# A change to a kernel

A Trainium2 kernel in Tile. Each change is traced through the code before it is run; then its result is given, and at the end why.

## The inputs

From the reference program:

~~~python
D_MODEL = 1024
BATCH = 1
SEQ = 512
DEPTH = 2
GRID_W = 64
CTX_LEN = 256
D_FF = 4 * D_MODEL
N_MOD = 6
MLA_HEADS = 8
QK_NOPE = 64
QK_ROPE = 32
QK_DIM = QK_NOPE + QK_ROPE
V_DIM = 64
MLA_WIDTH = MLA_HEADS * V_DIM
Q_LORA = 256
KV_LORA = 128
AXIS_DIM = QK_ROPE // 2
ROPE_THETA = 10000.0
Q_BLOCK = 128
SM_SCALE = 1.0 / math.sqrt(QK_DIM)
CONF_WIDTH = 256
CONF_K = 31
SC_WIDTH = 256
SC_K = 3
MIX_WIDTH = MLA_WIDTH + CONF_WIDTH + SC_WIDTH
Q_END = Q_LORA
KV_START = Q_END
KV_END = KV_START + KV_LORA
ROPE_END = KV_END + QK_ROPE
CONF_END = ROPE_END + 2 * CONF_WIDTH
IN_WIDTH = CONF_END + 3 * SC_WIDTH
EPS = 1e-6
DEPTH_2 = 1
HEAD_DIM = 64
ROPE_DIMS = HEAD_DIM // 4
ROPE_THETA_2 = 500000.0
NORM_EPS = 1e-6
NEG_INF = -1e30
NSA_HEADS = 8
NSA_KV_GROUPS = 2
NSA_Q_PER_KV = NSA_HEADS // NSA_KV_GROUPS
CMP_BLOCK = 32
CMP_STRIDE = 16
CMP_HIDDEN = 256
SLC_BLOCK = 64
SLC_TOPN = 16
FORCE_SCORE = 1e3
WIN = 512
NSA_QBLOCK = 64
DIL_PATTERNS = ((128, 1), (512, 4), (2048, 16))
def setup_inputs(seed=0):
    out = dict(first_inputs(seed))
    for name, value in second_inputs(seed + 1).items():
        if name != "x":
            out[name + "_2"] = value
    return out
def setup_inputs(seed=0):
    import zlib
    import numpy as np
    out = dict(_drawn_inputs(seed))
    spreads = {}
    factors = {'g_q': 4.124,
     'conf_dw_b': 3.534,
     'conf_ln_b': 4.733,
     'norm1_g_2': 4.546,
     'nsa_q_norm_2': 8.0,
     'nsa_k_norm_2': 8.0,
     'cmp_pe_k_2': 6.522,
     'dil_q_norm_2': 8.0,
     'dil_k_norm_2': 8.0,
     'cmp_pe_v_2': 6.922,
     'norm2_g_2': 8.0}
    for name, (base, spread) in spreads.items():
        noise = np.random.default_rng([zlib.crc32(name.encode()), seed]).standard_normal(out[name].shape)
        drawn = base * np.exp(spread * noise) if base else spread * noise
        out[name] = __import__('jax').numpy.asarray(drawn.astype(out[name].dtype))
    for name, factor in factors.items():
        out[name] = (out[name] * factor).astype(out[name].dtype)
    return out
~~~

## The kernel

This version passes the check below. Parts that the changes do not touch are left out, as marked.

~~~python
import numpy as np
import concourse.bass as bass
import concourse.tile as tile
from concourse import mybir
F32 = mybir.dt.float32
F32R = mybir.dt.float32r
BF16 = mybir.dt.bfloat16
AF = mybir.ActivationFunctionType
OP = mybir.AluOpType
AX = mybir.AxisListType
PSUM = bass.MemoryType.PSUM
D, S, SC, T = 1024, 512, 256, 768
# ... lines 13 to 17 left out
VSIZES = (("g_pre_mix", 8), ("g_post_mix", 8), ("g_pre_mlp", 8), ("g_post_mlp", 8), ("b_mod", 48),
          ("g_q", 2), ("g_kv", 1), ("conf_dw_b", 2), ("conf_ln_g", 2), ("conf_ln_b", 2), ("g_branch", 8),
          ("conf_dw_w", 62), ("sc_dw_w", 6))
VOFF = {}
# ... lines 22 to 25 left out
        _o += _c
for _n, _c in (("c", 16), ("norm1_g_2", 8), ("norm2_g_2", 8), ("hn", 10), ("pe", 32)):
    VOFF[_n] = (_o, _c)
    _o += _c
NV = _o
NG = 36
ALL = [(0, 512), (512, 768)]
LAT = [(256, 512), (512, 768)]
NRAW = 3
NWH = 3
NG2 = 32
GATE_AT = {"p": 1, ("c", 0): 1, ("c", 2): 1} | {("n",) + x: 1 for x in ((0, 1), (0, 3), (1, 2), (2, 0), (2, 3), (3, 2))} | {("d", jp, qb): 1 for jp in range(2) for qb in range(4) if jp + qb < 4}
# ... lines 38 to 43 stand in the diff
TBW = 16
NTB = S // TBW
DIL_ORDER = (9, 8, 11, 10, 13, 12, 15, 14, 17, 16, 19, 18)
GATE_ORDER = tuple(20 + 2 * d + i for i in range(2) for d in range(8))
# ... lines 48 to 51 left out
def tiles_of(w):
    k, n = w.shape
# ... lines 54 to 56 left out
def axial_tables():
# ... lines 58 to 64 left out
    c = np.ones((32, T), f)
# ... lines 66 to 68 left out
    tq = np.concatenate([np.ones((64, T), f), c, s], 0)
    tk = np.concatenate([c, s, np.zeros((64, T), f)], 0)
    return tq, tk
def pack(inp):
# ... lines 73 to 77 left out
    for l in range(2):
        for n, c in VSIZES:
            a = i[n][l]
            if n in ("conf_dw_w", "sc_dw_w"):
                vec.append(a.T.reshape(2, 128, -1).transpose(1, 0, 2).reshape(128, -1))
            else:
                vec.append(cols(a))
    vec.append(np.stack([cols(i["c"][0]), cols(i["c_ctx"])], -1).reshape(128, 16))
    vec.append(cols(i["norm1_g_2"]))
    vec.append(cols(i["norm2_g_2"]))
    hn = [i["nsa_q_norm_2"][None], i["nsa_k_norm_2"], i["dil_q_norm_2"], i["dil_k_norm_2"]]
    vec.append(np.tile(np.concatenate(hn, 0).T, (2, 1)))
    for n in ("cmp_pe_k_2", "cmp_pe_v_2"):
        vec.append(i[n].reshape(2, 16, 64).transpose(0, 2, 1).reshape(128, 16))
# ... lines 92 to 117 left out
    tq, tk = axial_tables()
    o["tq"], o["tk"] = tq, tk
# ... lines 120 to 131 left out
def rope2_tables(pos):
# ... lines 133 to 136 left out
    c = np.ones((64, n), f)
# ... lines 138 to 141 left out
def pack2(i, o):
# ... lines 143 to 147 left out
    mg = w[:, 3608:5656]
# ... lines 149 to 155 left out
    for d in range(8):
        sec += [mg[:, d * 128:d * 128 + 128], mg[:, 1024 + d * 128:1152 + d * 128]]
# ... lines 158 to 199 left out
class K:
    def __init__(self, tc, a, out):
# ... lines 202 to 205 left out
        self.wp = self.es.enter_context(tc.tile_pool(name="wp", bufs=3))
        self.s1 = self.es.enter_context(__import__("contextlib").ExitStack())
        self.sp = self.s1.enter_context(tc.tile_pool(name="sp", bufs=2))
        self.n = 0
        self.alt = False
    def nm(self, s):
        self.n += 1
        return f"{s}_{self.n}"
    def acc(self):
        return self.ps.tile([128, 1024], F32, tag="a", name=self.nm("a"), bufs=2)
    def acc1(self):
        return self.ps.tile([128, 512], F32, tag="b", name=self.nm("b"), bufs=4)
    def t(self, tag, shape, dt=F32, bufs=None, pool=None):
        if pool is None and 512 < shape[-1] <= T:
            return self.sp.tile([128, T], dt, tag="g", name=self.nm(tag), bufs=NG)[:, :shape[-1]]
        return (pool or self.sp).tile(shape, dt, tag=tag, name=self.nm(tag), bufs=bufs)
    def split(self, raw, shape):
        nc = self.nc
        hi = self.t("wh", shape, F32R, NWH, self.wp)
        lo = self.t("wl", shape, F32R, NWH, self.wp)
        nc.scalar.copy(hi, raw)
        nc.vector.tensor_tensor(lo, raw, hi, op=OP.subtract)
        return hi, lo
    def wunit(self, ap, shape=(128, 8, 128)):
        raw = self.t("raw", list(shape), F32, NRAW, self.wp)
        self.nc.sync.dma_start(out=raw, in_=ap)
        return self.split(raw, list(shape))
    def take(self, key, hold=False):
        if not self.ready:
            self.ready.append((self.plan[0][0], self.plan.popleft()[1]()))
# ... lines 236 to 238 left out
        while self.plan and len(self.ready) + self.held + (not hold) < NWH:
            self.ready.append((self.plan[0][0], self.plan.popleft()[1]()))
        return w
    def plan_layer(self, l):
        a = self.a
        r = [(("win", l, j), a["win"][l, j]) for j in WIN_ORDER]
        r += [(("wv", l), a["wvb"][l], (128, 512)), (("wk", l), a["wkb"][l])]
        r += [(("wq", l, i), a["wqb"][l, i]) for i in range(2)]
# ... lines 247 to 253 stand in the diff
        nc = self.nc
        for xi, wi in ((0, 0), (1, 0), (0, 1)):
            for o, xx in zip(outs, x):
                nc.tensor.matmul(o, w[wi], xx[xi], start=start and xi == 0 and wi == 0, stop=stop and wi == 1)
    def rstd(self, mean_ps, n):
        nc = self.nc
        v = self.t("rs_v", [128, T])[:, :n]
        y = self.t("rs_y", [128, T])[:, :n]
        nc.scalar.activation(y, mean_ps, AF.Abs_reciprocal_sqrt, bias=self.eps)
        nc.scalar.activation(v, y, AF.Square)
        nc.vector.scalar_tensor_tensor(v, mean_ps, EPS, v, op0=OP.add, op1=OP.mult)
        nc.vector.scalar_tensor_tensor(y, v, 3.0, y, op0=OP.subtract, op1=OP.mult)
        return y
    def ones_mean(self, src, n, dim):
        p = self.acc1() if n <= 512 else self.acc()
        o = self.ones[dim]
        for a in range(0, n, 512):
            b = min(a + 512, n)
            self.nc.tensor.matmul(p[:, a:b], o, src[:, a:b], start=True, stop=True)
        return p[:, :n]
    def sumsq(self, chunks, n):
        acc = None
# ... lines 276 to 284 stand in the diff
        nc.vector.tensor_tensor(acc, acc, s, op=OP.add)
        return acc
    def setup(self):
# ... lines 288 to 293 left out
        nc.gpsimd.dma_start(out=cst, in_=a["cst"])
        self.eye = cst[:, 0:128]
        self.msel = cst[:, 256:258]
        self.sel = cp.tile([128, 128], F32R, name="sel")
        nc.vector.tensor_copy(self.sel, cst[:, 128:256])
        self.tq = self.sp.tile([128, T], F32, name="tq")
        self.ones = {}
        for d in (1024, 512, 256, 128):
            o = cp.tile([128, 128], F32, name=f"ones{d}")
            nc.gpsimd.memset(o, 1.0 / d)
            self.ones[d] = o
# ... lines 305 to 310 left out
        o, _ = VOFF["c"]
# ... lines 312 to 314 left out
    def load_xc(self):
        self.xc = []
        for i in range(0, 8, 3):
            t = self.t("xc", [128, T])
            for k in range(i, min(i + 3, 8)):
                c = t[:, (k - i) * SC:(k - i) * SC + SC]
                self.nc.sync.dma_start(out=c, in_=self.a["cT"][k])
                self.xc.append(c)
    def xa(self, k, c0, c1):
        return self.xc[k][:, c0:c1] if c1 <= SC else self.x[k][:, c0 - SC:c1 - SC]
    def pipe(self, tasks):
        live, now = [], 0
        end = object()
        def go(g):
            n = next(g, end)
            if n is not end:
                live.append((now + n, g))
        for t in tasks:
# ... lines 333 to 335 left out
            if g is not None:
                go(g)
            for _, x in due:
                go(x)
        while live:
            now = min(d for d, _ in live)
            due, live[:] = [x for x in live if x[0] <= now], [x for x in live if x[0] > now]
            for _, x in due:
                go(x)
    def adv(self, n=1000):
        while n and self.bg:
            if next(self.bg[0], self) is self:
                self.bg.popleft()
                return
            n -= 1
    def g(self, l, name):
        o, c = VOFF[(l, name)] if l is not None else VOFF[name]
        return self.vecn[:, o:o + c]
    def v(self, l, name):
        o, c = VOFF[(l, name)] if l is not None else VOFF[name]
        return self.vec[:, o:o + c]
    def mod_load(self, l, g, tags=(("mraw", T, 3),) * 3):
        r = []
        k = 0
        for tag, w, bufs in tags:
            n = min(w // 256, 8 - k)
            w = self.t(tag, [128, w], bufs=bufs, pool=self.sp if bufs else None)[:, :256 * n].rearrange("p (k n) -> p k n", n=256)
# ... lines 363 to 366 left out
    def mod_group(self, l, g, ws):
        nc = self.nc
        p = self.acc1()
# ... lines 370 to 378 left out
        nc.vector.tensor_reduce(m, q.rearrange("p (c j r) -> p c r j", c=2, j=4)[:, :, 0:2, :], axis=AX.X, op=OP.add)
        b = self.v(l, "b_mod")[:, 2 * g:2 * g + 2]
        nc.vector.tensor_tensor(m, m, b[:, :, None].to_broadcast([128, 2, 2]), op=OP.add)
# ... lines 382 to 387 left out
    def tick(self, upto=1000):
        if self.fq and self.nfq < upto:
            self.nfq += 1
            self.fq.popleft()()
    def mod_fold(self, l, j, gname, plus_one, k0, k1):
        r = self.cp.tile([128, k1 - k0, 2], F32, name=self.nm("mf"))
        g = self.g(l, gname)[:, k0:k1, None].to_broadcast([128, k1 - k0, 2])
        m = self.mod[l][:, 8 * j + k0:8 * j + k1, :]
        if plus_one:
            self.nc.vector.scalar_tensor_tensor(r, m, 1.0, g, op0=OP.add, op1=OP.mult)
# ... lines 398 to 407 left out
    def pieces(self, r):
        return [(s, max(r[0], a), min(r[1], b)) for s, a, b in ((1, 0, SC), (0, SC, T)) if r[0] < b and r[1] > a]
    def prenorm(self, l, j, gname, mean, hs, rg):
        nc = self.nc
        x0, x1 = rg
        r = self.rstd(mean, x1 - x0)
        sh = self.mod[l][:, 8 * j:8 * j + 8, :]
        for k in range(8):
            gs = self.fold(l, j + 1, gname, True, k)
            t = self.t("pn_t", [128, T])
            for s, a, b in self.pieces(rg):
                hi, lo = hs[k][0][:, a:b], hs[k][1][:, a:b]
                u = t[:, a - x0:b - x0]
                nc.vector.scalar_tensor_tensor(u, self.xa(k, a, b), gs[:, s:s + 1], r[:, a - x0:b - x0], op0=OP.mult, op1=OP.mult)
                nc.scalar.activation(hi, u, AF.Identity, bias=sh[:, k, s:s + 1])
                nc.vector.scalar_tensor_tensor(lo, u, sh[:, k, s:s + 1], hi, op0=OP.add, op1=OP.subtract)
            yield
    def chain(self, l, j, gname, Y, ssq, nxt, hs, rg):
        nc = self.nc
        x0, x1 = rg
        w = x1 - x0
        r = self.rstd(self.ones_mean(ssq, w, 1024), w)
        mean = None
        for k in range(8):
            t = self.t("pn_t", [128, T])[:, :w]
            mg = self.fold(l, j, gname, False, k)
            nc.vector.tensor_tensor(t, Y[k][:, x0:x1], r, op=OP.mult)
            for s, a, b in self.pieces(rg):
                x = self.xa(k, a, b)
                nc.vector.scalar_tensor_tensor(x, t[:, a - x0:b - x0], mg[:, s:s + 1], x, op0=OP.mult, op1=OP.add)
            mean = self.meansq_x(mean, k, rg)
            yield
        if nxt:
            yield from self.prenorm(*nxt, mean, hs, rg)
        else:
            self.mean[rg] = mean
    def meansq_x(self, p, k, rg):
        nc = self.nc
# ... lines 446 to 457 stand in the diff
        self.alt = not self.alt
        if self.alt:
            p = self.acc()
            outs = [p[:, 512 * i:512 * i + x1 - x0] for i, (x0, x1) in enumerate(R)]
        else:
            outs = [self.acc1()[:, :x1 - x0] for x0, x1 in R]
        nk = len(hs)
        for n, k in enumerate(ks or range(nk)):
            self.mm3(outs, (w[0][:, k, :], w[1][:, k, :]),
                     [(hs[k][0][:, x0:x1], hs[k][1][:, x0:x1]) for x0, x1 in R], n == 0, n == nk - 1)
        return outs
    def unit(self, u, hs, R):
        for p, (x0, x1) in zip(self.lin(None, hs, R, self.take(u[0])), R):
            u[1](p, x0, x1)
    def stagger(self, units, hs, stages, n, upto):
        ws = []
        for i, u in enumerate(units):
            ws.append(self.take(u[0], i + 1 < len(units)))
        for i, stage in enumerate(stages):
            for j, rg in stage:
                units[j][1](self.lin(None, hs, [rg], ws[j])[0], *rg)
                self.adv(n)
                self.tick(upto)
            if i + 1 < len(stages):
                self.adv()
        self.held -= len(units) - 1
    def start(self, units, hs):
        rg = ALL[0]
        ws = [self.take(u[0], i < 2) for i, u in enumerate(units)]
        self.feed(0)
        p = self.acc()
        ps = [p[:, :512], p[:, 512:], self.acc()[:, :512]]
        for i in range(4):
# ... lines 491 to 494 left out
            else:
                mean = None
                for k in range(8):
                    mean = self.meansq_x(mean, k, ALL[1])
                self.bg.append(self.prenorm(0, 0, "g_pre_mix", mean, hs, ALL[1]))
# ... lines 500 to 502 left out
            if i == 3:
                self.adv()
        for u, p in zip(units, ps):
            u[1](p, *rg)
# ... lines 507 to 509 left out
    def to_hilo(self, src, n, dst=None):
        hi, lo = dst or (self.t("hi", [128, T], F32R)[:, :n], self.t("lo", [128, T], F32R)[:, :n])
# ... lines 512 to 514 left out
    def normed_hilo(self, c, r, g, n, dst=None):
        t = self.t("pn_t", [128, T])[:, :n]
        self.nc.vector.scalar_tensor_tensor(t, c, g, r, op0=OP.mult, op1=OP.mult)
        return self.to_hilo(t, n, dst)
    def layer(self, l, hs):
        nc, a = self.nc, self.a
        last = l == 1
        RS = LAT if last else ALL
        R = [(SC, T)] if last else ALL
        c0 = R[0][0]
        n = T - c0
        C = slice(c0, T)
        streams = [p for rg in R for p in ([(0, SC, T)] if last else [(1, 0, SC), (0, SC, T)])][:1 if last else 2]
        gb = self.g(l, "g_branch")
        ms = [None] * 8
        U, CV, sgs = [], [], {}
        wc = self.v(l, "conf_dw_w")
        bc = self.v(l, "conf_dw_b")
        def conf_g(j):
            sg = sgs[j] = self.t("sg", [128, T])
            return ("win", l, 4 + 2 * j), lambda p, x0, x1: nc.scalar.activation(sg[:, x0:x1], p, AF.Sigmoid)
        def conf_a(j):
            u = self.t("cu", [128, T + 60], bufs=2)
            for e in (slice(0, 15), slice(SC + 15, SC + 45), slice(T + 45, T + 60)):
                nc.gpsimd.memset(u[:, e], 0.0)
            U.append(u)
            CV.append(self.t("cv", [128, T]))
# ... lines 542 to 548 left out
        def conv(m):
            for tap, j in todo[:m]:
                wt = wc[:, j * 31 + tap:j * 31 + tap + 1]
                for s, x0, x1 in streams:
                    o0 = tap + (0 if s else 30)
                    src = U[j][:, x0 + o0:x1 + o0]
                    if tap == 0:
                        nc.vector.tensor_scalar(CV[j][:, x0:x1], src, wt, bc[:, j:j + 1], op0=OP.mult, op1=OP.add)
                    else:
                        nc.vector.scalar_tensor_tensor(CV[j][:, x0:x1], src, wt, CV[j][:, x0:x1], op0=OP.mult, op1=OP.add)
            del todo[:m]
        def conf_norm():
            conv(62)
            for x0, x1 in R:
                p = self.acc1()[:, :x1 - x0]
                for j in range(2):
                    nc.tensor.matmul(p, self.ones[256], CV[j][:, x0:x1], start=j == 0, stop=j == 1)
                for j in range(2):
                    nc.vector.tensor_tensor(CV[j][:, x0:x1], CV[j][:, x0:x1], p, op=OP.subtract)
            sq = self.sumsq([c[:, C] for c in CV], n)
            yield CN_Y
            r = self.rstd(self.ones_mean(sq, n, 256), n)
            for j in range(2):
                nc.vector.tensor_tensor(CV[j][:, C], CV[j][:, C], r, op=OP.mult)
                nc.scalar.activation(CV[j][:, C], CV[j][:, C], AF.Silu, scale=self.g(l, "conf_ln_g")[:, j:j + 1],
                                     bias=self.v(l, "conf_ln_b")[:, j:j + 1])
            sq = self.sumsq([c[:, C] for c in CV], n)
            yield CN_Y
            branch_norm(CV, sq, 4)
        def branch_norm(src, sq, k0):
            r = self.rstd(self.ones_mean(sq, n, 256), n)
            for k in range(2):
                ms[k0 + k] = self.hbuf()
                self.normed_hilo(src[k][:, C], r, gb[:, k0 + k:k0 + k + 1], n, [m[:, C] for m in ms[k0 + k]])
        SCV = []
        ws = self.v(l, "sc_dw_w")
        def sc_c(j):
            cg = sgs[j] = self.t("sg", [128, T])
            self.unit((("win", l, 8 + 3 * j), lambda p, x0, x1: nc.scalar.copy(cg[:, x0:x1], p)), hs, R)
            conv(NCONV)
        def sc_h(j):
            cg = sgs.pop(j)
            u = self.t("su", [128, T + 4], bufs=1)
            for e in (slice(0, 1), slice(SC + 1, SC + 3), slice(T + 3, T + 4)):
                nc.gpsimd.memset(u[:, e], 0.0)
            def out(p, x0, x1):
                for s, b, e in self.pieces((x0, x1)):
                    o = 1 if s else 3
                    nc.vector.tensor_tensor(u[:, b + o:e + o], p[:, b - x0:e - x0], cg[:, b:e], op=OP.mult)
            self.unit((("win", l, 9 + 3 * j), out), hs, R)
            cv = self.t("scv", [128, T])
            for tap in range(3):
                wt = ws[:, j * 3 + tap:j * 3 + tap + 1]
                for s, x0, x1 in streams:
# ... lines 603 to 606 left out
                    else:
                        nc.vector.scalar_tensor_tensor(cv[:, x0:x1], src, wt, cv[:, x0:x1], op0=OP.mult, op1=OP.add)
            SCV.append(cv)
            conv(NCONV // 2)
        def sc_b(j):
            cv = SCV[j]
            self.unit((("win", l, 10 + 3 * j), lambda p, x0, x1: nc.vector.tensor_tensor(cv[:, x0:x1], p, cv[:, x0:x1], op=OP.mult)), hs, R)
            conv(NCONV)
        def sc_norm():
            sq = self.sumsq([c[:, C] for c in SCV], n)
            yield 2
            branch_norm(SCV, sq, 6)
        ckv, qh, KT, QT, V = [], [], [], {}, []
        kv = {}
        def kv_u():
            z = kv["z"] = self.t("zkv", [128, T])
            return ("win", l, 0), lambda p, x0, x1: nc.scalar.copy(z[:, x0:x1], p)
        def kr_u():
            tk = self.t("tk", [128, T])
            self.late = lambda: nc.gpsimd.dma_start(out=tk, in_=a["tk"])
            if last:
                self.late()
            t = kv["r"] = self.t("zkv", [128, T])
            return ("win", l, 1), lambda p, x0, x1: nc.vector.tensor_tensor(t[:, x0:x1], p, tk[:, x0:x1], op=OP.mult)
        def kv_norm():
            sq = self.sumsq_add(None, kv["z"], T)
            yield 1
            r = self.rstd(self.ones_mean(sq, T, 128), T)
            ckv.extend(self.normed_hilo(kv["z"], r, self.g(l, "g_kv"), T))
        def kr_rows():
            kr = self.to_hilo(kv["r"], T)
            yield 1
            for i in range(4):
                KT.append((self.t("kh", [128, T], F32R), self.t("kl", [128, T], F32R)))
            for x0, x1 in ALL:
                p = self.acc1()[:, :x1 - x0]
# ... lines 643 to 651 left out
        def q_unit(j):
            z = self.t("zq", [128, T])
            self.unit((("win", l, 2 + j), lambda p, x0, x1: nc.scalar.copy(z[:, x0:x1], p)), hs, R)
            zq.append(z[:, C])
            conv(NCONV)
            if j == 1:
                sq = self.sumsq(zq, n)
                yield 1
                r = self.rstd(self.ones_mean(sq, n, 256), n)
                gq = self.g(l, "g_q")
                for i in range(2):
                    b = self.hbuf()
                    self.normed_hilo(zq[i], r, gq[:, i:i + 1], n, [x[:, C] for x in b])
                    qh.append(b)
        wt = {}
        def v_load():
            wt["v"] = self.take(("wv", l))
            if not last:
                nc.gpsimd.dma_start(out=self.tq, in_=a["tq"])
            for _ in range(4):
                V.append(self.t("V", [128, T]).rearrange("p (c v) -> p c v", c=6))
        def v_unit(c):
            p = self.acc1()
            cs = slice(c * 128, c * 128 + 128)
# ... lines 676 to 678 left out
        def k_head(h):
# ... lines 680 to 685 left out
            for x0, x1 in ALL:
                p = self.acc1()[:, :x1 - x0]
# ... lines 688 to 690 left out
        def q_head(h):
# ... lines 692 to 694 left out
            t = self.t("pn_t", [128, T])
            for x0, x1 in R:
                p = self.acc1()[:, :x1 - x0]
# ... lines 698 to 700 left out
                nc.vector.tensor_tensor(t[:, x0:x1], p, self.tq[:, x0:x1], op=OP.mult)
# ... lines 702 to 706 left out
        def att(i, c):
            nk = SC if c < 2 else T
            nkb = nk // 128
            if c < 2:
                pss = self.acc1().rearrange("p (e k) -> p e k", e=2)
                ps = [pss[:, e] for e in range(2)]
            else:
                ps = [self.acc()[:, :T] for e in range(2)]
            qsl = slice(c * 128, c * 128 + 128)
            Ps = []
            for e in range(2):
# ... lines 718 to 728 left out
                Ps.append(P)
            yield 5
            PT = []
            blocks = [(e, kc) for e in range(2) for kc in range(nkb)]
            for b0 in range(0, len(blocks), 4):
                p = self.acc1()
                for j, (e, kc) in enumerate(blocks[b0:b0 + 4]):
                    nc.tensor.transpose(p[:, j * 128:j * 128 + 128], Ps[e][:, kc * 128:kc * 128 + 128], self.eye)
                dst = self.t("PTq", [128, 512], bufs=6)
                nc.scalar.copy(dst, p)
                PT += [dst[:, j * 128:j * 128 + 128] for j in range(4)]
            yield 1
            if c % 2 == 0:
                po[i, c // 2] = self.acc1()[:, :256]
# ... lines 743 to 752 left out
            for rg in RS:
                if c * 128 + 128 == rg[1]:
                    sqa[rg] = self.sumsq_add(sqa.get(rg), ATT[i][:, rg[0]:rg[1]], rg[1] - rg[0])
        def att_norm(rg):
            x0, x1 = rg
            r = self.rstd(self.ones_mean(sqa[rg], x1 - x0, 512), x1 - x0)
            for k in range(4):
                if ms[k] is None:
                    ms[k] = self.hbuf()
                self.normed_hilo(ATT[k][:, x0:x1], r, gb[:, k:k + 1], x1 - x0, [m[:, x0:x1] for m in ms[k]])
        Y, sq = [], {}
        def wo_unit(i, k):
            rg = RS[i]
            x0, x1 = rg
            if i == 0:
                Y.append(self.t("y", [128, T]))
            p = self.lin(None, ms, [rg], self.take(("wo", l, i, k)), [4, 5, 6, 7, 0, 1, 2, 3])
            nc.scalar.copy(Y[k][:, x0:x1], p[0])
            sq[rg] = self.sumsq_add(sq.get(rg), Y[k][:, x0:x1], x1 - x0)
        def post(rg):
            self.bg.append(self.chain(l, 2, "g_post_mix", Y, sq[rg], (l, 3, "g_pre_mlp"), ms, rg))
# ... lines 774 to 786 stand in the diff
        for j in range(2):
            tasks += [L(sc_c, j), L(sc_h, j), tick, L(sc_b, j), tick]
        tasks += [v_load] + [L(v_unit, c) for c in range(6)]
        tasks += [L(k_head, 0), L(q_head, 0), L(k_head, 1), L(q_head, 1)]
        side = {(0, 3): sc_norm, CN_P: conf_norm, (3, 5): L(att_norm, RS[0])}
        for i in range(4):
            proj = [L(f, 2 * i + 2 + e) for e in range(2) for f in (k_head, q_head)] if i < 3 else [nop] * 4
            for c in range(2, 6) if last else range(6):
                tasks += [L(att, i, c), proj[c - 2] if c > 1 else nop, L(conv, NCA), side.get((i, c), tick)]
        tasks += [nop, nop, nop, nop]
        tasks += [L(wo_unit, 0, k) for k in range(4)]
# ... lines 798 to 813 stand in the diff
        def w1_unit(u):
            hl = self.hbuf()
            def out(p, x0, x1):
                t = self.t("pn_t", [128, T])
# ... lines 818 to 820 left out
            hid.append(hl)
            return ("w1", l, u), out
        for g in range(8):
# ... lines 824 to 837 stand in the diff
                        d = 2 * dd + e
                        p = self.lin(None, hid, RR, (w[0][:, e::2, :], w[1][:, e::2, :]))
                        for q, rg in zip(p, RR):
                            x0, x1 = rg
                            y = Y2[d][:, x0:x1]
                            if g == 0:
                                nc.scalar.copy(y, q)
# ... lines 845 to 858 stand in the diff
    def g2(self, tag="g2", w=S, dt=F32):
        return self.p2.tile([128, S], dt, tag="g2", name=self.nm(tag), bufs=self.ng2)[:, :w]
    def hilo2(self, src, w=S):
        hi, lo = self.g2("hi", w, F32R), self.g2("lo", w, F32R)
# ... lines 863 to 865 left out
    def rstd2(self, mean_ps, n):
        nc = self.nc
        v, y = self.g2("rv", n), self.g2("ry", n)
        nc.scalar.activation(y, mean_ps, AF.Abs_reciprocal_sqrt, bias=self.eps)
        nc.scalar.activation(v, y, AF.Square)
        nc.vector.scalar_tensor_tensor(v, mean_ps, EPS, v, op0=OP.add, op1=OP.mult)
        nc.vector.scalar_tensor_tensor(y, v, 3.0, y, op0=OP.subtract, op1=OP.mult)
        return y
    def norm2(self, gname, X, mean):
        nc = self.nc
        g = self.g(None, gname)
        hs = [[self.hp.tile([128, S], F32R, tag="hs", name=self.nm("hs"), bufs=16) for _ in range(2)] for _ in range(8)]
        for (x0, x1), m in mean.items():
# ... lines 879 to 886 left out
    def lin2(self, ap, hs, shape=(128, 8, 128)):
        w = self.wunit(ap, shape)
        p = self.acc1()
# ... lines 890 to 900 left out
    def stackk(self, z):
        r = [self.g2("zd") for _ in range(2)]
# ... lines 903 to 918 left out
    def lin2k(self, key, hs, wide=False):
        w = self.take(key)
        p = self.acc()[:, :S] if wide else self.acc1()
# ... lines 922 to 925 left out
    def block2(self):
        nc, a = self.nc, self.a
        X = self.x
        L = lambda f, *x: lambda: f(*x)
# ... lines 930 to 933 left out
        hs = self.norm2("norm1_g_2", X, {(x0 - SC, x1 - SC): m for (x0, x1), m in self.mean.items()})
        Z = {}
        o_hn, _ = VOFF["hn"]
        def rope_unit(j, gi, done):
            self.alt = not self.alt
            src = self.lin2k(("win2", j), hs, self.alt)
            yield from rope_stages(src, gi, S, "c", "s", done)
        def rope_stages(src, gi, n, ct, st, done):
            z, sq = self.g2("z", n), self.g2("sq", n)
            nc.scalar.copy(z, src)
            nc.scalar.activation(sq, z, AF.Square)
            yield 1
            p = self.acc1()[:, :n]
            nc.tensor.matmul(p, self.cc("bdo"), sq, start=True, stop=True)
            r = self.rstd2(p, n)
            nc.vector.scalar_tensor_tensor(z, z, self.vecn[:, o_hn + gi:o_hn + gi + 1], r, op0=OP.mult, op1=OP.mult)
            yield 1
            p = self.acc1()[:, :n]
# ... lines 952 to 954 left out
            nc.vector.tensor_tensor(z, z, self.cc(ct), op=OP.mult)
            nc.vector.tensor_tensor(z, z, t, op=OP.add)
            g = done(z)
            if g:
                yield from g
# ... lines 960 to 963 left out
        def split(name):
            def done(z):
                d = self.stackk(z)
                yield 2
# ... lines 968 to 976 left out
        def gates():
# ... lines 978 to 980 left out
            yield 1
            p = self.acc1()
# ... lines 983 to 999 left out
        o_pe, _ = VOFF["pe"]
# ... lines 1001 to 1109 left out
        def transposes(blocks, eng):
# ... lines 1111 to 1114 left out
            dst = self.g2("pt", n)
# ... lines 1116 to 1169 left out
        raw = self.t("P2", [128, 4, 256], bufs=4, pool=self.p2).rearrange("p b k -> p (b k)")
# ... lines 1171 to 1308 left out
        for d in range(8):
            p = self.lin2k(("wo2", d), M)
            nc.vector.tensor_tensor(X[d], X[d], p, op=OP.add)
            sq = self.g2("sq")
            nc.scalar.activation(sq, X[d], AF.Square)
            if d == 0:
                mean = self.acc()[:, :S]
            nc.tensor.matmul(mean, self.ones[1024], sq, start=d == 0, stop=d == 7)
        return self.norm2("norm2_g_2", X, {(0, S): mean})
    def peer(self, hs):
# ... lines 1319 to 1330 left out
        rg = self.es.enter_context(self.tc.tile_pool(name="rg", bufs=1))
# ... lines 1332 to 1351 left out
        OFF = [sum(CNT[:i]) for i in range(16)]
# ... lines 1353 to 1360 left out
        def route(b):
# ... lines 1362 to 1370 left out
            while i < 16:
                n = sum(1 for x in CNT[i:] if x == CNT[i])
                w = CNT[i]
                dst = cand[:, :, OFF[i]:OFF[i] + n * w].rearrange("p h (i j) -> p h i j", j=w)
# ... lines 1375 to 1396 left out
            for i in range(2, 16):
                st = self.t("stp", [128, 128], bufs=1, pool=rt)
                nc.vector.tensor_scalar(st, pf, float(OFF[i]), None, op0=OP.is_ge)
                nc.vector.tensor_tensor(ro, ro, st, op=OP.add)
                nc.vector.scalar_tensor_tensor(co, st, -float(CNT[i - 1]), co, op0=OP.mult, op1=OP.add)
            yield 7000
# ... lines 1403 to 1405 left out
            for c, rc in ((0, ro), (1, co)):
                for h2 in range(0, 8, 2):
# ... lines 1408 to 1412 left out
                    nc.vector.tensor_reduce(e12[:, c, 16 * h2:16 * h2 + 32], eq.rearrange("p h k m -> p (h k) m"),
                                            axis=AX.X, op=OP.add)
                    yield 1800
            p = self.acc1()
# ... lines 1417 to 1422 left out
            yield 0
        def weights(tb, share):
            gst = self.t("gst", [128, 128, TBW], bufs=2, pool=rt)
            for t8 in range(0, TBW, 4):
# ... lines 1427 to 1440 left out
                yield (2300, 0) if dve else (1200, 2350)
                p = self.acc()
# ... lines 1443 to 1447 left out
                nc.vector.tensor_tensor(gst[:, :, t8:t8 + 4].rearrange("p e t -> p t e"), q[:, :, 0], lo, op=OP.add)
                yield 600, 550
            nc.gpsimd.dma_start(out=G[tb], in_=gst)
        def routing():
            for ns in route(0):
                yield ns, 0
            for b in range(4):
                r = route(b + 1) if b < 3 else iter(())
                due = 0.0
                for tb in range(NTB // 4 * b, NTB // 4 * (b + 1)):
                    for ns in weights(tb, SHARE if b == 3 else 0):
                        yield ns
                        due += ROUTE_NS
                        while due > 0:
                            ns = next(r, None)
                            if ns is None:
                                break
                            due -= ns
                            yield ns, 0
                for ns in r:
                    yield ns, 0
        def up(e, ahead):
            p = self.lin2(a["pu"][e], hs)
            ga = self.t("ga", [128, S], bufs=NGA, pool=rg)
# ... lines 1472 to 1479 left out
        for ns in routing():
            due = [x + y for x, y in zip(due, ns)]
            while max(due) > PEER_NS and todo:
# ... lines 1483 to 1486 left out
        for g in range(16):
# ... lines 1488 to 1491 left out
            for e in range(8):
                if 8 * g + e in GA:
                    ga = self.t("ga", [128, S], bufs=NGA, pool=rg)
# ... lines 1495 to 1503 left out
                hid.append((hi, lo))
            for d in range(8):
                p = self.lin2(a["pv"][g, d], hid)
                nc.vector.tensor_tensor(X[d], X[d], p, op=OP.add)
    def build(self, upto=None):
# ... lines 1509 to 1511 left out
        self.fq, self.bg, self.mw, self.nfq = deque(), deque(), None, 0
        self.plan, self.ready, self.held = deque(), deque(), 0
        self.folds, self.mean = {}, {}
        self.plan_layer(0)
        self.plan_layer(1)
        self.mod = [self.cp.tile([128, 48, 2], F32, name=f"mod{l}") for l in range(2)]
        hs = [self.hbuf() for _ in range(8)]
        mean = None
        for k in range(8):
            mean = self.meansq_x(mean, k, ALL[0])
        slots = {2: (("cu", T + 60, 2), ("cu", T + 60, 2), ("su", T + 4, 1)), 6: (("mraw", T, 3),) * 3, 3: (("PTq", 512, 6),) * 4}
        load = lambda g: self.mod_load(0, g, slots.get(g, (("mg", T, None),) * 3))
        ws = {g: load(g) for g in (0, 4)}
        norm = self.prenorm(0, 0, "g_pre_mix", mean, hs, ALL[0])
        def feed(i):
# ... lines 1527 to 1537 left out
        hs = self.layer(0, hs)
# ... lines 1539 to 1548 left out
        if upto is None:
# ... lines 1550 to 1555 left out
def kernel(**inputs):
    import concourse.bacc as _bacc
    from concourse.bass_utils import run_bass_kernel_spmd as _run
# ... lines 1559 to 1561 left out
    for n, a in packed.items():
        arrays[f"in_{n}_dram"] = a
        aps[n] = nc.dram_tensor(f"in_{n}_dram", a.shape, mybir.dt.from_np(a.dtype), kind="ExternalInput").ap()
# ... lines 1565 to 1570 left out
~~~

## The check

Each version is built for the chip and then run in the instruction-level simulator with its race detector on. The run must end, and the outputs must be finite and agree with the reference within bounds. A version can fail by a data race, a semaphore race, a deadlock, NaN or inf, wrong values, a read of memory that it has not written, or a refusal by the build. The simulator fills memory that was never written with NaN and refuses most reads of bytes that still belong to an earlier tile. Tile gives a tile its slot at its first write; tiles of one tag take their slots in the order in which the code first writes them, while other ready work may be reordered; a deadlock over slots is found when the kernel is built.

## Change 1, to the kernel above

~~~diff
--- before.py
+++ after.py
@@ -38,6 +38,17 @@
 NGA = 6
 NCONV = 5
 NCA = 3
+TK_A = (16, 36)
+TK_P = 1
+ADV_P = 3
+ADV_P0 = 0
+MP = 0
+STN = 8
+ADV_G = 0
+ADV_D = 2
+TK_B = (20, 40)
+TK_M = (24, 40)
+TK_S = 28
 CN_P = (2, 3)
 CN_Y = 5
 NOH = 2
@@ -247,7 +258,7 @@
         r += [(("wo", l, i, k), a["wo"][l, k]) for i in range(2) for k in range(8)]
         for g in range(8):
             r += [(("w1", l, 4 * g + u), a["w1"][l, 4 * g + u]) for u in range(4)]
-            for i in range(2 if g == 7 else 1):
+            for i in range(3 - l if g == 7 else 1):
                 r += [(("w2", l, g, dd), a["w2"][l, g, dd].rearrange("p k (e n) -> p (k e) n", n=128)) for dd in range(4)]
         self.plan.extend((x[0], lambda x=x: self.wunit(*x[1:])) for x in r)
     def mm3(self, outs, w, x, start, stop):
@@ -276,9 +287,9 @@
         for c in chunks:
             acc = self.sumsq_add(acc, c, n)
         return acc
-    def sumsq_add(self, acc, c, n):
+    def sumsq_add(self, acc, c, n, dst=None):
         nc = self.nc
-        s = self.t("ssq" if acc is None else "sqt", [128, T])[:, :n]
+        s = dst if acc is None and dst is not None else self.t("ssq" if acc is None else "sqt", [128, T])[:, :n]
         nc.scalar.activation(s, c, AF.Square)
         if acc is None:
             return s
@@ -446,12 +457,17 @@
         x0, x1 = rg
         w = x1 - x0
         s = self.t("sqt", [128, T])[:, :w]
-        if k == 0:
-            p = self.acc1()[:, :w]
         for _, a, b in self.pieces(rg):
             nc.scalar.activation(s[:, a - x0:b - x0], self.xa(k, a, b), AF.Square)
-        nc.tensor.matmul(p, self.ones[1024], s, start=k == 0, stop=k == 7)
-        return p
+        if k == 0:
+            p = [self.acc1()[:, :w], None]
+        if MP and k % 2 == 0:
+            p[1] = s
+            return p
+        if MP:
+            nc.vector.tensor_tensor(s, s, p[1], op=OP.add)
+        nc.tensor.matmul(p[0], self.ones[1024], s, start=k <= MP, stop=k == 7)
+        return p[0] if k == 7 else p
     def lin(self, ap, hs, R, w=None, ks=None):
         if w is None:
             w = self.wunit(ap)
@@ -774,13 +790,13 @@
         L = lambda f, *x: lambda: f(*x)
         U1 = lambda f, j: lambda: self.unit(f(j), hs, R)
         CV1 = L(conv, NCONV)
-        tick = L(self.tick, 36 if last else 16)
+        tick = L(self.tick, TK_A[l])
         def nop():
             pass
         if last:
             b, m, c = (512, T), (256, 512), (0, 256)
             stages = [[(j, b) for j in range(3)], [(j, m) for j in range(3)], [(0, c), (1, c)]]
-            self.stagger([kv_u(), kr_u(), conf_g(0)], hs, stages, 6, 28)
+            self.stagger([kv_u(), kr_u(), conf_g(0)], hs, stages, STN, TK_S)
         else:
             self.start([kv_u(), kr_u(), conf_g(0)], hs)
         tasks = [kv_norm, kr_rows, U1(conf_a, 0), tick, U1(conf_g, 1), CV1, U1(conf_a, 1), CV1, tick, L(q_unit, 0), L(q_unit, 1), tick]
@@ -798,16 +814,20 @@
         tasks += [L(att_norm, RS[1])]
         tasks += [L(wo_unit, 0, k) for k in range(4, 8)]
         self.pipe(tasks)
-        while self.nfq < (36 if last else 16):
+        while self.nfq < TK_A[l]:
             self.tick()
         if not last:
             self.load_xc()
         post(RS[0])
+        self.adv(ADV_P0)
         for k in range(8):
             wo_unit(1, k)
             self.adv(2)
+        for _ in range(TK_P):
+            self.tick(40)
         self.adv()
         post(RS[1])
+        self.adv(ADV_P)
         hs = ms
         Y2 = [self.t("y", [128, T]) for _ in range(8)]
         sq2 = {}
@@ -824,14 +844,14 @@
             hid = []
             if g == 0:
                 us = [w1_unit(u) for u in range(3)]
-                self.stagger(us, hs, [[(j, rg) for j in range(len(us))] for rg in RS], 6, 40 if last else 20)
+                self.stagger(us, hs, [[(j, rg) for j in range(len(us))] for rg in RS], STN, TK_B[l])
             for u in range(len(hid), 4):
                 self.unit(w1_unit(4 * g + u), hs, R)
                 if g < 6:
-                    self.tick(40 if last else 24)
+                    self.tick(TK_M[l])
             if g == 7:
                 hs = None if last else [self.hbuf() for _ in range(8)]
-            for RR in [R] if g < 7 else [[r] for r in (RS if last else RS[::-1])]:
+            for RR in [R] if g < 7 else [[r] for r in (RS if last else [(512, T), (256, 512), (0, 256)])]:
                 for dd in range(4):
                     w = self.take(("w2", l, g, dd))
                     for e in range(2):
@@ -845,14 +865,15 @@
                             else:
                                 nc.vector.tensor_tensor(y, y, q, op=OP.add)
                             if g == 7:
-                                sq2[rg] = self.sumsq_add(sq2.get(rg), y, x1 - x0)
-                        self.adv(2)
+                                if not sq2:
+                                    sq2["t"] = self.t("ssq", [128, T])
+                                sq2[rg] = self.sumsq_add(sq2.get(rg), y, x1 - x0, sq2["t"][:, x0:x1])
+                        self.adv(ADV_D)
                 if g == 7:
                     rg = RR[0]
                     self.adv()
-                    for x0, x1 in [rg] if rg[0] else [(256, 512), (0, 256)]:
-                        self.bg.append(self.chain(l, 5, "g_post_mlp", Y2, sq2[rg][:, x0 - rg[0]:x1 - rg[0]],
-                                                  None if last else (1, 0, "g_pre_mix"), hs, (x0, x1)))
+                    self.bg.append(self.chain(l, 5, "g_post_mlp", Y2, sq2[rg], None if last else (1, 0, "g_pre_mix"), hs, rg))
+                    self.adv(ADV_G)
         if last:
             self.adv()
         return hs
~~~

### Trace

1. The hunks, in order.
   - Constants: eleven new names, module level, numbers only.
   - `plan_layer`: the last group's w2 blocks are queued `3 - l` times: three for layer 0, two for layer 1.
   - `sumsq_add`: optional `dst` as the first square's destination.
   - `meansq_x`: the carried value becomes a list `[psum, None]`, and the `acc1()` call moves below the squares.
   - `layer`, first part: tick limits and stagger count from constants (6 becomes 8).
   - After the wo units: `adv(0)`, one added `tick(40)`, `adv(3)`.
   - Last w2 group: layer 0 runs three 256-column pieces, one shared `ssq` tile (tag "g") for all pieces, one chain per piece.

2. Are all new names bound before use? `TK_A`, `TK_P`, `ADV_P`, `ADV_P0`, `MP`, `STN`, `ADV_G`, `ADV_D`, `TK_B`, `TK_M` and `TK_S` all stand at module level. `TK_A[l]` gives 16 and 36, `TK_B[l]` 20 and 40, `TK_M[l]` 24 and 40, `TK_S` 28: the old literals. The names change no limit.

3. Weight order. Layer 0, g = 7: the loop is `[(512, T), (256, 512), (0, 256)]`, each with four `self.take(("w2", l, g, dd))`, so 12 takes. The plan has `range(3)` times four = 12 entries in dd order 0..3, 0..3, 0..3. Layer 1: `RS` is `LAT`, two pieces, 8 takes, and `3 - 1 = 2` gives 8 entries. For g < 7 both sides give four. The next entry after layer 0 is again layer 1's first win block, so the queue stays aligned. Each entry is its own `wunit` with its own raw load, so a repeat does not reuse a freed tile.

4. `meansq_x` with `MP = 0`. At k = 0 the squares go into `s`, then `p = [acc1[:, :w], None]`. `if MP and k % 2 == 0` is false, `if MP` is false. The matmul writes `p[0]` with `start=k <= 0` and `stop=k == 7`: start at k = 0 only. For k = 0..6 the list is returned; at k = 7 `p[0]`, the AP. At k = 3 the incoming `p` is the list, so `p[0]` is valid. Do callers ever use an early return as an AP? `chain`, `start` and `build` each run `range(8)` and pass `mean` on only after the loop. The moved `acc1()` changes no slot order, because the slot is taken at the first write, the same matmul as before. The Trainium skill's PSUM page says the first matmul of a group must clear the bits over its bank; that still holds, and each group has its own bank-sized tile.

5. The shared `ssq` tile. First trip in layer 0: d = 0, rg = (512, 768); `sq2` is empty, so `sq2["t"]` becomes a [128, 768] tile. `sq2.get(rg)` is None, so `s = dst`, columns 512:768, 256 wide, matching `n = 256`; the Square writes it and it is returned. At d = 1 `acc` is set, so `s` is a fresh `sqt` and `acc` accumulates it. Middle piece (256, 512): `sq2` is not empty, so the tile stays, and d = 0 writes columns 256:512. Last piece: columns 0:256. Does any chain read unwritten columns? `chain` gets `sq2[rg]`, a slice with all 256 columns written; `ones_mean` reads `src[:, 0:256]` of it. In layer 1 columns 0:256 stay unwritten, but the pieces are only (256, 512) and (512, 768), and nothing reads the rest. The string key is never looked up as a range.

6. Could that tile cause a slot deadlock in tag "g"? It is live from piece one to the last chain's mean. The old code held one `ssq` tile per piece, two of them, with the last also living to the final chain. Simultaneous use does not grow, and its last reader does not wait on any tile that needs its slot.

7. Chain order for layer 0. A chain has 8 yields plus 8 in `prenorm`, so 17 `next` calls end it. Piece one: `self.adv()` finds no older work, then chain (512, 768) is appended. Piece two: `adv(ADV_D)` runs eight times by 2 = 16 calls, and `self.adv()` makes the 17th, which pops it; chain (256, 512) is appended. Piece three drains that one likewise and appends (0, 256). Layer 1 therefore starts with one generator pending, where the old code had two.

8. Does layer 1 then read `hs` before it is written? Stage 0 reads 512:768, done in piece two. Between units `adv(8)` runs three times, 24 available calls, and the pending chain ends at its 17th. Stage 1 reads 256:512, done in piece three. Stage 2 reads 0:256, written during stage 0. `adv` on an empty queue falls through its `while`. Every column is written in code order before its first read, and Tile orders the rest by access.

9. After the wo units. `adv(0)` leaves the loop at once. The first chain has 17 calls: eight `adv(2)` and the final `adv()`. The added `tick(40)` comes before that `adv()`, moving `nfq` from 16 to 17, or 36 to 37; it only pops the next queued group earlier. The later limits of 20/24 and 40 still bound the rest: layer 0 has three stagger ticks per stage and then 21 unit ticks, ample to reach 24. The bodies queued in `fq` are left out, but order within the queue is unchanged.

10. `adv(3)` after `post(RS[1])`. It starts the second chain, whose prenorm writes `ms` columns of `RS[1]`. Do wo units still read those? All eight `wo_unit(1, k)` are issued above. Its `ssq` is complete. The w1 stagger's stage 0 reads `RS[0]` columns, finished by the `adv()` just before. Stage 1 needs the second chain: 3 + 8 + 6 = 17 calls end it within the second unit's advance. `Y2` is first written after that.

11. PSUM tag "b": one generator is advanced at a time, so one open mean bank stands beside short-lived tiles in four slots. In layer 1's final group two means may be held for `self.mean`, under keys (256, 512) and (512, 768). That is as before, with the same `adv(2)`.

12. Coverage: Y2 columns 512:768, 256:512 and 0:256 each get the g = 7 addition once, and each piece gets one chain, whose `pieces` keep it inside one stream. The arithmetic per column is the old one, only split differently.

13. Weighing. No fault was found. The riskiest new access is the slice of one shared `ssq` tile by three chains; `sq2["t"][:, x0:x1]` with the full-width Square at d = 0 closes it. The forecast is that the version passes, with some doubt left for the unseen `fq` bodies and `take` lines.

Verdict before the run: it passes the check (chance of passing: 91 in 100).

### Result

The version deadlocked.

~~~text
DeadlockException: Deadlock detected!
Tile su_1691_10136 (needed by I-10137, InstMemset from kernel.py::609) is waiting for a slot of tag 'su' of pool 'sp' (bufs=1); all of that tag's slots are held by su_1666_9977.
Tile mraw_1548_9312 (needed by I-9313, InstDMACopy from kernel.py::374) is waiting for a slot of tag 'mraw' of pool 'sp' (bufs=3); all of that tag's slots are held by mraw_993_5349, mraw_994_5351, mraw_995_5353.
Tile wh_1495_9087 (needed by I-9089, InstTensorCopy from kernel.py::237) is waiting for a slot of tag 'wh' of pool 'wp' (bufs=3); all of that tag's slots are held by wh_1449_8892, wh_1462_8952, wh_1480_9023.
Tile raw_1594_9627 (needed by I-9628, InstDMACopy from kernel.py::242) is waiting for a slot of tag 'raw' of pool 'wp' (bufs=3); all of that tag's slots are held by raw_1494_9085, raw_1507_9147, raw_1522_9208.
Tile hl_1367_8521 (needed by I-8949, InstTensorScalarPtr from kernel.py::434) is waiting for a slot of tag 'g' of pool 'sp' (bufs=36); all of that tag's slots are held by hh_1318_8236, hh_1327_8304, hh_1335_8371, hh_1344_8439, hh_1352_8506, hh_1354_8508, hh_1356_8510, hh_1358_8512, hh_1360_8514, hh_1362_8516, hh_1364_8518, hh_1366_8520, hl_1319_8237, hl_1328_8305, hl_1336_8372, hl_1345_8440, hl_1353_8507, hl_1355_8509, hl_1357_8511, hl_1359_8513, hl_1361_8515, hl_1363_8517, hl_1365_8519, pn_t_1460_8946, ssq_1372_8542, xc_752_3925, xc_753_3929, xc_754_3933, y_848_4414, y_849_4415, y_850_4416, y [cut]
If the tiles on a line above must be live at the same time, raise bufs= for their tag or give some of them another tag.
  line 1587, in kernel: with tile.TileContext(nc) as tc:
~~~

## Trying a fix

The 'g' line fails: hl_1367, written at line 434 by the first chain's prenorm, gets none of 36 slots. Held are four hidden pairs (8), hs without that tile (15), pn_t_1460, ssq_1372, three xc, and by count eight y (the list is cut). The other four lines are likely consequences. The three-piece loop set it off: chain (512, T) now writes every hs pair before piece three, whose matmuls still read hid. Formerly the last two pairs came after hid's last matmul. Piece three with chain two needs 8 + 16 + 8 + 3 + 1 = 36, plus r and one scratch tile: 38. A repair must free two slots. Idle 'cu' takes one hidden pair and idle 'su' the shared sum, without relying on unknown space for a larger NG.

~~~diff
--- before.py
+++ after.py
@@ -833,5 +833,5 @@
         sq2 = {}
         def w1_unit(u):
-            hl = self.hbuf()
+            hl = [self.t("cu", [128, T + 60], F32R, bufs=2)[:, :T] for _ in range(2)] if u == 28 else self.hbuf()
             def out(p, x0, x1):
                 t = self.t("pn_t", [128, T])
@@ -867,5 +867,5 @@
                             if g == 7:
                                 if not sq2:
-                                    sq2["t"] = self.t("ssq", [128, T])
+                                    sq2["t"] = self.t("su", [128, T + 4], bufs=1)
                                 sq2[rg] = self.sumsq_add(sq2.get(rg), y, x1 - x0, sq2["t"][:, x0:x1])
                         self.adv(ADV_D)
~~~

At piece three with chain two, the program-order count in 'g' falls from 38 to 35 of 36. Both 'cu' slots are free after conf_norm, and 'su' after sc_h; layer 1 asks for them again only after the hidden pair and the sum are last read. No space is added. Risks are the left-out body of w1_unit, which may expect hbuf's exact form, unseen modulation loads in these tags, and a second shortage in PSUM. The slice to T keeps the hidden tiles' shape, so passing is likely. Chance of passing: 85 in 100.

The patched version passed the check.

The run confirms that the two moves clear the deadlock; the patched version was not run on a chip. No run tested either move alone. The patch cures the fault and keeps all of the change. It gives up two idle "cu" slots and the "su" slot, whose layer 1 tiles now wait for the hidden pair and the sum. "A repair must free two slots" is too strong: `NG = 38` would supply them, where space allows. The fit of the pair to `hbuf` rests on left-out lines.

## Why change 1 failed

The deciding rule is the check's statement on slot order: a tile gets its slot at its first write, in code order within a tag. The second chain's scratch tiles therefore queue behind the blocked write, and `meansq_x` cannot make the first write to that chain's bank in tag "b" without such a scratch tile. The later matmuls of piece three that read `hid` and take a tile of tag "b" queue behind that bank, so `hid` is not freed. Before the change, `hid` had its last reader in code order ahead of the last `hs` pairs.

On a chip. The build stops while the instructions are being ordered, so no program exists and nothing reaches a chip.

The trace in hindsight. Step 6 went wrong: "Simultaneous use does not grow, and its last reader does not wait on any tile that needs its slot." No count of tag "g" was made, and only `ssq` was considered.

Step 7 counted the 16 calls correctly and so placed k = 7 at the end of piece two, with a whole piece still to read `hid`, yet drew nothing from it.

Step 11 called the other "b" tiles short-lived without asking whether `meansq_x`'s bank could wait on tag "g". The counts of weights in step 3 and of columns in step 12 hold, and the patched version leaves both as they were.

To carry over. When a loop that reads long-lived tiles is split into more pieces with background work between them, add up the live tiles of the shared tag at each background first write. Where the sum exceeds the tag's slots, check that a reader which frees a slot can still run before that write, and that nothing it needs queues behind the write.
